# A change to a kernel

A Trainium2 kernel in Tile. Each change is traced through the code before it is run; then its result is given, and at the end why.

## The inputs

From the reference program:

~~~python
D_MODEL = 1024
BATCH = 1
SEQ = 256
DEPTH = 1
GRID_W = 64
CTX_LEN = 256
FNET_DIM = 512
FNET_GROUPS = 4
FNET_GROUP_DIM = FNET_DIM // FNET_GROUPS
HG_DIM = 512
HG_HEADS = 4
HG_HEAD_DIM = HG_DIM // HG_HEADS
HG_CHUNK = 16
D_FF = 2816
CONV_K = 3
N_MOD = 6
EPS = 1e-6
OFF_FNET = 0
OFF_Q = OFF_FNET + FNET_DIM
OFF_FF = OFF_Q + HG_DIM
OFF_FB = OFF_FF + HG_DIM
OFF_I = OFF_FB + HG_DIM
OFF_G = OFF_I + HG_DIM
OFF_GA = OFF_G + HG_DIM
OFF_GB = OFF_GA + D_MODEL
IN_DIM = OFF_GB + D_MODEL
N_MEM = 256
MIX_WIDTH = D_MODEL
POOL_WIDTH = MIX_WIDTH // 2
POOL_GROUPS = 4
POOL_GROUP_DIM = POOL_WIDTH // POOL_GROUPS
POOL_WINDOWS = (2, 4, 8, 16)
GLA_VALUE_WIDTH = MIX_WIDTH - POOL_WIDTH
GLA_KEY_WIDTH = GLA_VALUE_WIDTH // 2
GLA_HEADS = 4
GLA_DK = GLA_KEY_WIDTH // GLA_HEADS
GLA_DV = GLA_VALUE_WIDTH // GLA_HEADS
GLA_GATE_RANK = 16
GLA_GATE_NORMALIZER = 16.0
GLA_CHUNK = 64
OFF_Q_2 = POOL_WIDTH
OFF_K = OFF_Q_2 + GLA_KEY_WIDTH
OFF_V = OFF_K + GLA_KEY_WIDTH
def setup_inputs(seed=0):
    out = dict(first_inputs(seed))
    for name, value in second_inputs(seed + 1).items():
        if name != "x":
            out[name + "_2"] = value
    return out
def setup_inputs(seed=0):
    import zlib
    import numpy as np
    out = dict(_drawn_inputs(seed))
    spreads = {}
    factors = {'ctx': 3.802,
     'c_ctx': 3.253,
     'hg_lb': 8.0,
     'hg_onorm_g': 3.762,
     'ffn_conv_b': 7.614,
     'gk_b_2': 3.334,
     'gla_norm_w_2': 2.92,
     'norm_xattn_w_2': 8.0,
     'norm_mem_w_2': 6.968,
     'ffn_conv_b_2': 45.449,
     'norm_ffn_w_2': 8.0}
    for name, (base, spread) in spreads.items():
        noise = np.random.default_rng([zlib.crc32(name.encode()), seed]).standard_normal(out[name].shape)
        drawn = base * np.exp(spread * noise) if base else spread * noise
        out[name] = jnp.asarray(drawn.astype(out[name].dtype))
    for name, factor in factors.items():
        out[name] = (out[name] * factor).astype(out[name].dtype)
    return out
~~~

## The kernel

This version passes the check below. Parts that the changes do not touch are left out, as marked.

~~~python
# ... lines 1 to 3 stand in the diff
import numpy as np
import concourse.bass as bass
import concourse.tile as tile
from concourse import mybir
from concourse._compat import with_exitstack
F32 = mybir.dt.float32
F32R = mybir.dt.float32r
I8 = mybir.dt.uint8
AF = mybir.ActivationFunctionType
ALU = mybir.AluOpType
AX = mybir.AxisListType
P = 128
T = 256
D = 1024
KT = D // P
NH = 4
# ... lines 20 to 26 stand in the diff
VECS = {}
_n = 0
for _name, _w in (
    ("c", 8), ("cc", 8), ("hlb0", 4), ("hlb1", 4), ("n1g", 8), ("mng", 8), ("adab", 48),
    ("ong", 4), ("n2g", 8), ("fg", 8), ("cb1", 44), ("cw1", 44 * 9),
    ("nmg", 8), ("psc", 4), ("gkb", 2), ("gng", 1), ("nxg", 8), ("nfg", 8),
    ("cb2", 44), ("cw2", 44 * 3), ("nlg", 8),
):
    VECS[_name] = (_n, _w)
    _n += _w
NV = _n
NV0 = VECS["cb1"][0]
# ... lines 39 to 45 stand in the diff
            self.eng = eng
        def __getattr__(self, name):
            def call(*args, **kw):
                ins = getattr(self.eng, name)(*args, **kw)
                if ordered[0]:
# ... lines 51 to 57 stand in the diff
    wl_p = ctx.enter_context(tc.tile_pool(name="wlo", bufs=4))
    p8 = ctx.enter_context(tc.tile_pool(name="p8", bufs=9))
    p4 = ctx.enter_context(tc.tile_pool(name="p4", bufs=13))
    tmp = ctx.enter_context(tc.tile_pool(name="tmp", bufs=3))
    sm = ctx.enter_context(tc.tile_pool(name="sm", bufs=3))
    pa = ctx.enter_context(tc.tile_pool(name="pa", bufs=4, space=bass.MemoryType.PSUM))
    pb = ctx.enter_context(tc.tile_pool(name="pb", bufs=4, space=bass.MemoryType.PSUM))
    def bank(which="a"):
        if which == "a":
            return pa.tile([P, 512], F32, tag="a", name="psa")
        return pb.tile([P, 512], F32, tag="b", name="psb")
    def a8(name, shape=(P, KT, T), dt=F32):
        return p8.tile(list(shape), dt, tag="a8", name=name)
    def a4(name, shape=(P, NH, T), dt=F32):
        return p4.tile(list(shape), dt, tag="a4", name=name)
    def t2k(name, shape=(P, 512)):
        return tmp.tile(list(shape), F32, tag="t2", name=name, bufs=2)
    def t1k(name, shape=(P, T)):
        return tmp.tile(list(shape), F32, tag="t1", name=name, bufs=5)
    def halves(t, b, w):
        return t.rearrange("p (n two b) -> p n two b", two=2, b=b)[:, :, w, :]
    def cross(t, b, first=0):
        (_, parts), (d, _), (_, n) = t[:, first].ap[0], t.ap[1], t.ap[2]
        d = d if first == 0 else -d
        return bass.AP(t.tensor, t[:, first].offset, [list(t.ap[0]), [2 * b, n // (2 * b)], [d + b, 2], [1, b]])
    mem = a8("mem")
    vec = const.tile([P, NV], F32, name="vec")
    nc.scalar.dma_start(out=vec[:, 0:NV0], in_=a["vecs"][:, 0:NV0])
    def vc(name, i=0, n=None):
        o, w = VECS[name]
        n = w - i if n is None else n
        return vec[:, o + i:o + i + n]
    ident = const.tile([P, P], F32, name="ident")
# ... lines 91 to 97 stand in the diff
    masks = const.tile([P, 7, P], I8, name="masks")
# ... lines 99 to 120 stand in the diff
    nc.sync.dma_start(out=w[1], in_=a["wk"][0][:, 1024:])
    nc.sync.dma_start(out=sel, in_=a["sel"])
    nc.sync.dma_start(out=ident, in_=a["ident"])
    for i in (1, 2, 3):
        fetch("wk", i)
# ... lines 126 to 148 stand in the diff
        if next(turn) % 4 < deep:
            return a4("w" + kind, (P, 1024), F32R)
        pool = wh_p if kind == "h" else wl_p
        return pool.tile([P, 1024], F32R, tag="w" + kind, name="w" + kind)
    def take(name, chunk, k):
        n = where[name, chunk, k]
        split_to(n + AHEAD)
        return parts[n]
# ... lines 157 to 172 stand in the diff
                pass
    def weave(main, *sides):
        for n, _ in enumerate(main, 1):
            for side, every in sides:
                if n % every == 0:
                    next(side, None)
    def mm3(ps, lh, ll, rh, rl, start, stop, skip=False):
        te.matmul(ps, lhsT=lh, rhs=rh, start=start, stop=False, skip_group_check=skip)
        te.matmul(ps, lhsT=lh, rhs=rl, start=False, stop=False, skip_group_check=skip)
        te.matmul(ps, lhsT=ll, rhs=rh, start=False, stop=stop, skip_group_check=skip)
    def fm_tiles(name, chunks, kt, acts, evac, outer=False):
        per, i = 1024 // (kt * P), 0
        def part(ps, hi, lo, j, ah, al, k0, k1):
            for k in range(k0, k1):
                o = (j * kt + k) * P
                mm3(ps[:, :T], hi[:, o:o + P], lo[:, o:o + P], ah[:, k, :], al[:, k, :], k == 0, k == kt - 1)
        if outer:
            (ah, al), = acts
            n = 2 if per == 1 else 1
            todo = [(bank(), *take(name, c, p), j) for c in chunks[:n] for p in range(2) for j in range(per)]
            for k in range(kt):
                for ps, hi, lo, j in todo:
                    part(ps, hi, lo, j, ah, al, k, k + 1)
                yield
            for ps, hi, lo, j in todo:
                evac(i, ps[:, :T])
                i += 1
            chunks = chunks[n:]
        for c in chunks:
            for p in range(2):
                hi, lo = take(name, c, p)
                for j in range(per):
                    for n, (ah, al) in enumerate(acts):
                        ps = bank()
                        part(ps, hi, lo, j, ah, al, 0, kt)
                        evac(i, ps[:, :T]) if len(acts) == 1 else evac(i, n, ps[:, :T])
                        yield
                    i += 1
    def tm_tiles(name, chunks, acts, evac):
        banks = [bank() for _ in range(2 * len(acts))]
        k = 0
        for c in chunks:
            for p in range(2):
                hi, lo = take(name, c, p)
                for kk in range(2):
                    rh, rl = hi[:, kk * 512:(kk + 1) * 512], lo[:, kk * 512:(kk + 1) * 512]
                    for j, ps in enumerate(banks):
                        ah, al = acts[j // 2]
# ... lines 221 to 226 left out
                    yield
        for j, ps in enumerate(banks):
            evac(j, ps)
    def rstd_tm(accs, n, width):
        ps = bank("b")
        for j in range(n):
            for i, acc in enumerate(accs):
                te.matmul(ps[:, j:j + 1], lhsT=acc[:, j * P:(j + 1) * P], rhs=ones[:, 0:1],
                          start=i == 0, stop=i == len(accs) - 1)
        return rsqrt(ps, n, width)
    def rsqrt(ps, n, width):
        r = sm.tile([P, 8], F32, tag="rs", name="rs")
        v.tensor_scalar(out=r[:, :n], in0=ps[:, :n], scalar1=1.0 / width, scalar2=EPS, op0=ALU.mult, op1=ALU.add)
        q = sm.tile([P, 8], F32, tag="rq", name="rq")
        g.tensor_tensor(out=q[:, :n], in0=r[:, :n], in1=nhalf[:, :n], op=ALU.pow)
        return q
    def spread(q, cols, ps):
        for i, j in enumerate(cols):
            dg = sm.tile([P, P], F32, tag="dg", name="dg")
            v.tensor_scalar(out=dg, in0=ident, scalar1=q[:, j:j + 1], scalar2=None, op0=ALU.mult)
            te.matmul(ps[:, i * P:(i + 1) * P], lhsT=ones, rhs=dg, start=True, stop=True)
    class Sq:
        def __init__(self):
# ... lines 250 to 256 stand in the diff
            s.activation(out=q, in_=xt, func=AF.Square)
            if k == KT - 1:
                self.accs.append(q)
            else:
# ... lines 261 to 272 stand in the diff
    def hilo4(name):
        return a4(name + "h", dt=F32R), a4(name + "l", dt=F32R)
# ... lines 275 to 291 stand in the diff
                          start=i == 0, stop=i == n - 1, tile_position=(0, 32 * j))
            if i % 2 and i < n - 1:
                yield
        e = t2k("adae")
        s.copy(e, ps)
        yield
        pm = bank()
        m, nb = (8, 4) if n == 8 else (2, 2)
        for i in range(4):
            te.matmul(pm[:, m * i:m * i + m], lhsT=e[:, i * P:(i + 1) * P], rhs=sel[:, 0:8] if n == 8 else sel[:, 8:10],
                      start=True, stop=True)
        pv = pm[:, 0:4 * m].rearrange("p (i j w) -> p j i w", i=4, j=nb)
        c = slice(2 * first, 2 * first + 4 * nb)
        for w, dst in enumerate((mx, mc)[:2 if first == 0 else 1]):
# ... lines 306 to 315 stand in the diff
        spread(q, (0, 1), ps)
        r = sm.tile([P, T], F32, tag="rb", name=name, bufs=1)
        s.copy(r, ps[:, :T])
        return q, r
    lb = const.tile([P, 4], F32, name="lb")
    omlb = const.tile([P, 4], F32, name="omlb")
    mxl = const.tile([P, 4], F32, name="l0")
    v.tensor_tensor(out=mxl, in0=vc("hlb0"), in1=vc("hlb1"), op=ALU.max)
    e0 = const.tile([P, 8], F32, name="l1")
    v.tensor_tensor(out=e0[:, 0:4], in0=vc("hlb0"), in1=mxl, op=ALU.subtract)
    v.tensor_tensor(out=e0[:, 4:8], in0=vc("hlb1"), in1=mxl, op=ALU.subtract)
    e1 = const.tile([P, 8], F32, name="l2")
    s.activation(out=e1, in_=e0, func=AF.Exp)
    e2 = const.tile([P, 4], F32, name="l3")
    v.tensor_tensor(out=e2, in0=e1[:, 0:4], in1=e1[:, 4:8], op=ALU.add)
    e3 = const.tile([P, 4], F32, name="l4")
    v.reciprocal(e3, e2)
    v.tensor_tensor(out=lb, in0=e1[:, 0:4], in1=e3, op=ALU.mult)
    v.tensor_scalar(out=omlb, in0=lb, scalar1=-1.0, scalar2=1.0, op0=ALU.mult, op1=ALU.add)
    mems = hilo8("mem")
    split_to(0)
    for k in range(KT):
        gain_split_k(mem, vc("mng", k, 1), mems, k)
    kT = a8("kT")
    vM = a8("vM", (P, 2, D))
    qm, rm = [], []
    waiting = []
    def k_evac(i, ps):
        if i == 0:
            mem_sq = Sq()
            for k in range(KT):
                mem_sq.add(mem[:, k, :], k)
            waiting.append(mem_sq)
        if i == 2:
            q, r = rstd_both(waiting.pop(0), "rm")
            qm.append(q)
            rm.append(r)
        waiting.append((i, ps))
        while rm and waiting:
            i, ps = waiting.pop(0)
            v.tensor_tensor(out=kT[:, i, :], in0=ps, in1=rm[0], op=ALU.mult)
    def mem_values(half):
        return tm_tiles("wv", (2 * half, 2 * half + 1), [mems],
                        lambda j, ps: s.activation(out=vM[:, j, half * 512:(half + 1) * 512], in_=ps, func=AF.Copy,
                                                   scale=qm[0][:, j:j + 1]))
    hx, hc = [], []
    psx = bank("b")
    def stats(i, src):
        sq = Sq()
        for k in range(KT):
            sq.add(src[:, k, :], k)
        yield
        q = rstd_tm(sq.accs, 2, D)
# ... lines 369 to 392 stand in the diff
    keys, values, values2 = fm_tiles("wk", (0, 1, 2, 3), KT, [mems], k_evac), mem_values(0), mem_values(1)
    blocks, x_stats, c_stats = ada(0, 8, "b"), stats(0, x), stats(1, cx)
    step(keys, 3)
    nc.sync.dma_start(out=x, in_=a["xT"])
    fetch("wv", 1)
    fetch_ada(2)
    fetch("wv", 2)
    fetch_ada(3)
    step(keys, 2)
    v.memset(cs, 0.0)
    for i, nm in enumerate(("c", "cc")):
        sg = sm.tile([P, 8], F32, tag="csg", name="csg")
        s.activation(out=sg, in_=vc(nm), func=AF.Sigmoid)
        v.tensor_tensor(out=cs[:, :, i], in0=sg, in1=vc(nm), op=ALU.mult)
    step(keys)
    for gen, n in ((blocks, 1), (keys, 3), (values, 2), (blocks, 1), (values, 2),
                   (x_stats, 1), (values, 3), (x_stats, 1), (values, 2), (x_stats, 1), (blocks, 1)):
        step(gen, n)
    nc.sync.dma_start(out=cx, in_=a["ctxT"])
    fetch("wv", 3)
# ... lines 413 to 419 stand in the diff
    for gen, n in ((blocks, 1), (values2, 1), (c_stats, 1), (x_normed, 2)):
        step(gen, n)
    split_to(q_piece + 2)
    step(x_normed, 2)
    split_to(q_piece + 3)
    for gen, n in ((values2, 3), (x_normed, 4)):
        step(gen, n)
    tc.keep_in_program_order(nc.sync.dma_start(out=vec[:, NV0:], in_=a["vecs"][:, NV0:]))
    level = sm.tile([P, P], F32, tag="dg", name="level")
    tc.keep_in_program_order(nc.sync.dma_start(out=level, in_=a["level"]))
    for li, b in enumerate(LEVELS):
        g.tensor_scalar(out=masks[:, li, :], in0=level, scalar1=float(b), scalar2=None, op0=ALU.is_equal)
    ada_rest, ada_last = itertools.chain(ada(8, 8, "b"), ada(16, 4)), ada(20, 4)
    Q = a4("Q")
    def silu_evac(dst):
        def evac(i, ps):
            sg = t1k("sg")
            s.activation(out=sg, in_=ps, func=AF.Sigmoid)
            v.tensor_tensor(out=dst[:, i, :], in0=ps, in1=sg, op=ALU.mult)
        return evac
    queries = fm_tiles("wi", (2, 3), KT, [hx], silu_evac(Q), outer=True)
    step(queries, 8)
    step(c_normed, 8)
    run(queries)
    ordered[0] = False
    Fg, Kg = [a4("Fg", (P, 2, 2, T)) for _ in range(2)], [a4("Kg", (P, 2, 2, T)) for _ in range(2)]
    Cg, Lg = [a4("Cg", (P, 2, 2, T)) for _ in range(2)], [a4("Lg", (P, 2, 2, T)) for _ in range(2)]
    def gate_evac(d):
        def evac(h, n, ps):
            f, k = ((Fg, Kg), (Cg, Lg))[n]
            f, k = f[h // 2][:, d, h % 2, :], k[h // 2][:, d, h % 2, :]
            sg = t1k("sg")
            s.activation(out=sg, in_=ps, func=AF.Sigmoid)
            v.tensor_scalar(out=f, in0=sg, scalar1=omlb[:, h:h + 1], scalar2=lb[:, h:h + 1],
                            op0=ALU.mult, op1=ALU.add)
            v.tensor_scalar(out=k, in0=f, scalar1=-1.0, scalar2=1.0, op0=ALU.mult, op1=ALU.add)
        return evac
    weave(itertools.chain(fm_tiles("wi", (4, 5), KT, [hx, hc], gate_evac(0)),
                          fm_tiles("wi", (6, 7), KT, [hx, hc], gate_evac(1))),
          (ada_rest, 2))
    V = a8("V", (P, 4, 512))
    run(tm_tiles("wiv", (0, 1), [hx, hc], lambda j, ps: s.copy(V[:, j, :], ps)))
    rows = []
    def hgrn():
        S0 = a4("S0", (P, 2, NH, P))
        for d in range(2):
            E = a4("E")
            for h in range(NH):
# ... lines 468 to 478 stand in the diff
            Et = a4("Et", (P, 2, NH, P))
            for j in range(2):
                ps = bank("b")
                for h in range(NH):
                    te.transpose(ps[:, h * P:(h + 1) * P], E[:, h, j * P:(j + 1) * P], ident)
                s.copy(Et[:, j], ps.rearrange("p (h d) -> p h d", h=NH))
            ps = bank("b")
# ... lines 486 to 489 left out
            s.copy(S0[:, d], ps.rearrange("p (h d) -> p h d", h=NH))
            yield
        QG = [a4("QG", (P, 2, 2, T)) for _ in range(2)]
        KS = a4("KS")
        for hp in range(2):
            hs = slice(2 * hp, 2 * hp + 2)
            for d in range(2):
                v.tensor_tensor(out=QG[hp][:, 1 - d], in0=Q[:, hs], in1=Fg[hp][:, d], op=ALU.mult)
            v.tensor_tensor(out=KS[:, hs], in0=Kg[hp][:, 0], in1=Kg[hp][:, 1], op=ALU.add)
        Ad = a4("Ad", (P, NH, 2, P))
        At = a4("At", (P, NH, 2, P))
        for hp in range(2):
            ps = bank("b").rearrange("p (h j t) -> p h j t", h=2, j=2)
# ... lines 503 to 556 left out
        for h in range(NH):
            o = o_ps[h // 2][:, (h % 2) * T:(h % 2) * T + T]
            hs = slice(h * P, (h + 1) * P)
# ... lines 560 to 566 left out
    def readout(rows, ng, gate, hi, lo):
        sq = a4("rosq")
# ... lines 569 to 612 left out
    weave(itertools.chain(
# ... lines 614 to 617 left out
        fm_tiles("wi", (8, 9), KT, [hx], silu_evac(G)),
        fourier()), (recur, 2), (ada_rest, 5))
    run(ada_rest)
    run(recur)
# ... lines 622 to 624 left out
    readout(rows, lambda h: vc("ong", h, 1), G, lambda h: ybs[0][:, h, :], lambda h: ybs[1][:, h, :])
    mh, ml = hilo8("m")
    def gb_evac(i, ps):
        t = t1k("gbt")
        v.tensor_tensor(out=t, in0=ps, in1=GB[:, i, :], op=ALU.mult)
        v.tensor_tensor(out=t, in0=t, in1=GA[:, i, :], op=ALU.add)
        split(t, mh[:, i, :], ml[:, i, :])
    run(fm_tiles("wb", (0, 1), NH, [ybs], gb_evac))
    x1 = a8("x1")
    sq1 = Sq()
    def res_evac(dst, src, gain, after):
        def evac(i, ps):
            if gain is None:
                v.tensor_tensor(out=dst[:, i, :], in0=ps, in1=src[:, i, :], op=ALU.add)
            else:
                v.scalar_tensor_tensor(out=dst[:, i, :], in0=ps, scalar=gain(i), in1=src[:, i, :],
                                       op0=ALU.mult, op1=ALU.add)
# ... lines 642 to 681 stand in the diff
                o = i * P
                te.matmul(dn[i], lhsT=dh[:, o:o + P], rhs=gh, start=j == 0 and i % 2 == 0, stop=False,
                          skip_group_check=True)
# ... lines 685 to 703 stand in the diff
            return vc("cw1", f * 9 + i, 1)
# ... lines 705 to 735 stand in the diff
    gm2, pw = gp[:, 0], gp[:, 1]
    nc.sync.dma_start(out=gm2, in_=a["pool1"])
# ... lines 738 to 744 stand in the diff
    g.tensor_tensor(out=qr[:, 0:2], in0=q1[:, 0:2], in1=nhalf[:, 0:2], op=ALU.pow)
    v.tensor_tensor(out=q1[:, 2:4], in0=qr[:, 0:2], in1=qr[:, 0:2], op=ALU.mult)
    v.tensor_tensor(out=q1[:, 2:4], in0=ps[:, :, 1], in1=q1[:, 2:4], op=ALU.mult)
    v.tensor_scalar(out=q1[:, 2:4], in0=q1[:, 2:4], scalar1=1.0 / D, scalar2=EPS, op0=ALU.mult, op1=ALU.add)
# ... lines 749 to 779 stand in the diff
    yg = a4("yg", (P, 1024))[:, 0:512]
    for i in range(2):
        v.tensor_scalar(out=yg[:, i * T:(i + 1) * T], in0=ps[:, i * T:(i + 1) * T], scalar1=vc("gkb", i, 1), scalar2=None,
                        op0=ALU.add)
    tt = a4("yt", (P, 1024))
    t1, t2 = tt[:, 0:512], tt[:, 512:1024]
    s.activation(out=t1, in_=yg, func=AF.Abs)
    s.activation(out=t1, in_=t1, func=AF.Exp, scale=-1.0)
    s.activation(out=t1, in_=t1, func=AF.Ln, bias=1.0)
    v.scalar_tensor_tensor(out=t1, in0=yg, scalar=0.0, in1=t1, op0=ALU.min, op1=ALU.subtract)
    s.activation(out=t1, in_=t1, func=AF.Tanh, scale=1.0 / 32.0)
    v.tensor_scalar(out=t2, in0=t1, scalar1=-1.0, scalar2=1.0, op0=ALU.mult, op1=ALU.add)
    v.reciprocal(yg, t2)
    GT = a4("GT", (P, 4 * T))
    Gd = GT[:, 0:2 * T].rearrange("p (i t) -> p i t", i=2)
    v.scalar_tensor_tensor(out=Gd.rearrange("p i t -> p (i t)"), in0=t1, scalar=1.0, in1=yg, op0=ALU.add, op1=ALU.mult)
    V2, P2, R2 = a4("V2", (P, 2, 512)), a4("P2", (P, 2, 512)), a4("R2")
    rows = []
    def gla(Tg):
        QG = a4("QG", (P, 2, 2, T))
        KG = a4("KG", (P, 1024))[:, 0:512].rearrange("p (i t) -> p i t", i=2)
# ... lines 801 to 818 left out
        for li, b in enumerate(LEVELS):
# ... lines 820 to 827 left out
            dst = A2.rearrange("p i j r (n two b) -> p (i j r) n two b", two=2, b=b)[:, :, :, 1, :]
            src = ps.rearrange("p i j (r n b) -> p (i j r) n b", r=2, b=b)
# ... lines 830 to 845 left out
        ps = bank("b").rearrange("p (i r t) -> p i r t", i=2, r=2)
# ... lines 847 to 851 left out
        for h in range(NH):
            i, r = h // 2, h % 2
            o = o_ps[h // 2][:, (h % 2) * T:(h % 2) * T + T]
            hs = slice(h * P, (h + 1) * P)
# ... lines 856 to 882 left out
        tm_tiles("wv2", (0, 1), [(xh, xl)],
                 lambda j, ps: s.activation(out=V2[:, j, :], in_=ps, func=AF.Copy, scale=q2[:, j:j + 1])),
        tm_tiles("wp2", (0, 1), [(xh, xl)],
                 lambda j, ps: s.activation(out=P2[:, j, :], in_=ps, func=AF.Copy, scale=q2[:, j:j + 1])),
        fm_tiles("wr2", (0, 1), KT, [(xh, xl)], r2_evac),
# ... lines 888 to 890 left out
    x3 = a8("x3")
# ... lines 892 to 894 left out
    _, r3 = rstd_both(sq3, "r3")
    qT = a8("qT")
    ch, cl = hilo8("c")
    def attend(h):
        ps = bank("b").rearrange("p (j m) -> p j m", j=2)
# ... lines 900 to 905 left out
        nm = sm.tile([P, 2], F32, tag="snm", name="snm")
        v.tensor_scalar(out=nm, in0=m, scalar1=-0.0625, scalar2=None, op0=ALU.mult)
        e = t2k("pe", (P, 2, T))
        sums = sm.tile([P, 2], F32, tag="ssum", name="ssum")
        for j in range(2):
            s.activation(out=e[:, j, :], in_=ps[:, j, :], func=AF.Exp, scale=0.0625, bias=nm[:, j:j + 1],
                         accum_out=sums[:, j:j + 1])
        ri = sm.tile([P, 2], F32, tag="sri", name="sri")
        v.reciprocal(ri, sums)
        for j in range(2):
            v.tensor_scalar(out=e[:, j, :], in0=e[:, j, :], scalar1=ri[:, j:j + 1], scalar2=None, op0=ALU.mult)
        pt = bank("b").rearrange("p (k t) -> p k t", k=2)
# ... lines 918 to 922 left out
        for d in range(2):
            po = bank("b")
# ... lines 925 to 927 left out
            split(po[:, :T], ch[:, 2 * h + d, :], cl[:, 2 * h + d, :])
    def q_evac(i, ps):
        v.tensor_tensor(out=qT[:, i, :], in0=ps, in1=r3, op=ALU.mult)
        if i % 2 == 1:
# ... lines 932 to 959 stand in the diff
    s.copy(r5, ps5[:, :T])
    for k in (0, 6, 1, 2, 7, 3, 4, 5):
        if k < 6:
            v.tensor_tensor(out=y[:, k, :], in0=y[:, k, :], in1=ps5[:, :T], op=ALU.mult)
# ... lines 964 to 971 left out
def _fm(w):
    k, n = w.shape
    kt, nt = k // P, n // P
    per = CH // (kt * P)
    t = w.reshape(kt, P, nt // per, per, P).transpose(2, 1, 3, 0, 4)
    return _c(t.reshape(nt // per, P, CH))
# ... lines 978 to 981 left out
def _up(w):
    t = w.reshape(KT, P, 2, NF, P).transpose(3, 1, 2, 0, 4)
# ... lines 984 to 1022 left out
def layout(i):
    i = {k: np.asarray(v) for k, v in i.items()}
    w_in, w2 = i["w_in"][0], i["w_in_2"][0]
    cols = {
# ... lines 1027 to 1036 left out
    wg = np.zeros((D, P), np.float32)
# ... lines 1038 to 1069 left out
~~~

## The check

Each version is built for the chip and then run in the instruction-level simulator with its race detector on. The run must end, and the outputs must be finite and agree with the reference within bounds. A version can fail by a data race, a semaphore race, a deadlock, NaN or inf, wrong values, a read of memory that it has not written, or a refusal by the build. The simulator fills memory that was never written with NaN and refuses most reads of bytes that still belong to an earlier tile. Tile gives a tile its slot at its first write; tiles of one tag take their slots in the order in which the code first writes them, while other ready work may be reordered; a deadlock over slots is found when the kernel is built.

## Change 1, to the kernel above

~~~diff
--- before.py
+++ after.py
@@ -1,3 +1,4 @@
+import functools
 import itertools
 import math
 from contextlib import ExitStack
@@ -20,7 +21,7 @@
 FF = 2816
 NF = FF // P
 CH = 2048
-LAG = 2
+LAG = 3
 AHEAD = 2
 EPS = 1e-6
 LEVELS = (1, 2, 4, 8, 16, 32, 64)
@@ -39,7 +40,6 @@
 @with_exitstack
 def model(ctx: ExitStack, tc: tile.TileContext, a: dict, out: bass.AP):
     nc = tc.nc
-    g = nc.gpsimd
     ordered = [True]
     class Engine:
         def __init__(self, eng):
@@ -51,7 +51,7 @@
                     tc.keep_in_program_order(ins)
                 return ins
             return call
-    v, s, te = Engine(nc.vector), Engine(nc.scalar), Engine(nc.tensor)
+    v, s, te, g = Engine(nc.vector), Engine(nc.scalar), Engine(nc.tensor), Engine(nc.gpsimd)
     const = ctx.enter_context(tc.tile_pool(name="const", bufs=1))
     wr_p = ctx.enter_context(tc.tile_pool(name="wraw", bufs=6))
     wh_p = ctx.enter_context(tc.tile_pool(name="whi", bufs=4))
@@ -91,7 +91,7 @@
     sel = const.tile([P, 10], F32, name="sel")
     ones = const.tile([P, P], F32, name="ones")
     v.memset(ones, 1.0)
-    zero = const.tile([P, T], F32, name="zero")
+    zero = const.tile([P, 1], F32, name="zero")
     v.memset(zero, 0.0)
     nhalf = const.tile([P, 8], F32, name="nhalf")
     v.memset(nhalf, -0.5)
@@ -99,22 +99,20 @@
     x = a8("x")
     cx = a8("cx")
     fetched = {}
-    def raw_chunk(name, i, n=2, place=None):
-        if (name, i) in fetched:
-            return fetched.pop((name, i))
-        ws = []
-        for k in range(n):
-            w = place() if place else wr_p.tile([P, 1024], F32, tag="wr", name="wr")
-            nc.sync.dma_start(out=w, in_=a[name][i][:, k * 1024:(k + 1) * 1024])
-            ws.append(w)
-        return ws
-    def fetch(name, i):
-        fetched[name, i] = raw_chunk(name, i)
+    def raw(name, i, k, place=None):
+        if (name, i, k) in fetched:
+            return fetched.pop((name, i, k))
+        w = place() if place else wr_p.tile([P, 1024], F32, tag="wr", name="wr")
+        nc.sync.dma_start(out=w, in_=a[name][i][:, k * 1024:(k + 1) * 1024])
+        return w
+    def fetch(name, i, place=None):
+        for k in range(2):
+            fetched[name, i, k] = raw(name, i, k, place)
     def fetch_ada(nb):
         for r in range(2):
-            fetched["ada", nb * 2 + r] = raw_chunk("ada", nb * 2 + r, place=lambda: a4("ada", (P, 1024)))
+            fetch("ada", nb * 2 + r, lambda: a4("ada", (P, 1024)))
     w = [wr_p.tile([P, 1024], F32, tag="wr", name="wr") for _ in range(2)]
-    fetched["wk", 0] = w
+    fetched["wk", 0, 0], fetched["wk", 0, 1] = w
     nc.sync.dma_start(out=w[0], in_=a["wk"][0][:, 0:1024])
     for k in range(0, KT, 2):
         nc.sync.dma_start(out=mem[:, k:k + 2, :], in_=a["memT"][:, k:k + 2, :])
@@ -126,23 +124,23 @@
     fetch_ada(0)
     fetch("wv", 0)
     fetch_ada(1)
-    def fm_plan(name, chunks, n=2, deep=0):
-        return [(name, c, k, deep, v) for c in chunks for k in range(n)]
-    def ffn_plan(up, down, lo_up, lo_dn):
+    def fm_plan(name, chunks, n=2, deep=0, eng=v):
+        return [(name, c, k, deep, eng) for c in chunks for k in range(n)]
+    def ffn_plan(up, down, lo_up, lo_dn, first=()):
         p = []
         for j in range(NF + LAG):
             if j < NF:
-                p += [(up, j, k, 2, lo_up[k]) for k in range(2)]
-            if j >= LAG and (j - LAG) % 2 == 0:
-                p += [(down, (j - LAG) // 2, k, 2, lo_dn[k]) for k in range(2)]
+                p += [(up, j, k, 2, first[j][k] if j < len(first) else lo_up[k]) for k in range(2)]
+            if j >= LAG:
+                p.append((down, (j - LAG) // 2, (j - LAG) % 2, 2, lo_dn))
         return p
     plan = (
         fm_plan("wk", range(4)) + fm_plan("wv", range(4)) + fm_plan("wi", (2, 3), deep=4) + fm_plan("wi", (4, 5, 6, 7)) + fm_plan("wiv", (0, 1))
         + fm_plan("wi", (10, 11, 12, 13, 14, 15, 16, 17, 8, 9, 0, 1)) + fm_plan("wa", (0, 1)) + fm_plan("wb", (0, 1))
-        + fm_plan("wo", range(4)) + ffn_plan("up1", "dn1", (v, g), (g, g)) + fm_plan("wg", (0,), 1)
-        + fm_plan("wqk", (0, 1)) + fm_plan("wv2", (0, 1)) + fm_plan("wp2", (0, 1)) + fm_plan("wr2", (0, 1))
+        + fm_plan("wo", range(4)) + ffn_plan("up1", "dn1", (v, g), g, ((v, v), (g, g))) + fm_plan("wqk", (0, 1), deep=2, eng=g)
+        + fm_plan("wg", (0,), 1, eng=g) + fm_plan("wv2", (0, 1)) + fm_plan("wp2", (0, 1)) + fm_plan("wr2", (0, 1))
         + fm_plan("wo2", range(4)) + fm_plan("wq", range(4)) + fm_plan("wxo", range(4))
-        + ffn_plan("up2", "dn2", (v, v), (v, v)))
+        + ffn_plan("up2", "dn2", (v, v), v))
     where = {p[:3]: i for i, p in enumerate(plan)}
     parts, turn = [], itertools.count()
     def part_tile(kind, deep):
@@ -157,16 +155,11 @@
     def split_to(n):
         while len(parts) <= min(n, len(plan) - 1):
             nm, c, kk, deep, eng = plan[len(parts)]
-            w = raw_chunk(nm, c, 1 if nm == "wg" else 2) if kk == 0 else rest.pop()
-            if kk == 0 and len(w) == 2:
-                rest.append(w[1])
-            if kk == 0:
-                w = w[0]
+            w = raw(nm, c, kk)
             hi, lo = part_tile("h", deep), part_tile("l", deep)
             s.activation(out=hi, in_=w, func=AF.Copy)
             eng.tensor_tensor(out=lo, in0=w, in1=hi.bitcast(F32), op=ALU.subtract)
             parts.append((hi, lo))
-    rest = []
     def run(*gens):
         for gen in gens:
             for _ in gen:
@@ -250,7 +243,7 @@
             self.accs = []
         def add(self, xt, k):
             if not self.accs:
-                self.accs.append(sm.tile([P, T], F32, tag="sqa", name="sqa", bufs=2))
+                self.accs.append(sm.tile([P, T], F32, tag="sqa", name="sqa", bufs=1))
                 s.activation(out=self.accs[0], in_=xt, func=AF.Square)
                 return
             q = t1k("sq")
@@ -261,12 +254,15 @@
                 v.tensor_tensor(out=self.accs[0], in0=self.accs[0], in1=q, op=ALU.add)
     class SqSum:
         def __init__(self, cols, n):
-            self.ps, self.cols, self.n = bank(), cols, n
-        def add(self, xt, k):
-            q = t1k("sq")
-            s.activation(out=q, in_=xt, func=AF.Square)
+            self.cols, self.n, self.q = cols, n, {}
+        def square(self, xt, k):
+            self.q[k] = t1k("sq")
+            s.activation(out=self.q[k], in_=xt, func=AF.Square)
+        def add(self, k):
+            if k == 0:
+                self.ps = bank("b")
             for j in range(2):
-                te.matmul(self.ps[:, j * self.n:(j + 1) * self.n], lhsT=q[:, j * P:(j + 1) * P], rhs=self.cols(k),
+                te.matmul(self.ps[:, j * self.n:(j + 1) * self.n], lhsT=self.q[k][:, j * P:(j + 1) * P], rhs=self.cols(k),
                           start=k == 0 and j == 0, stop=k == KT - 1, skip_group_check=True)
     def hilo8(name):
         return a8(name + "h", dt=F32R), a8(name + "l", dt=F32R)
@@ -275,17 +271,13 @@
     def split(src, hi, lo):
         s.activation(out=hi, in_=src, func=AF.Copy)
         v.tensor_tensor(out=lo, in0=src, in1=hi.bitcast(F32), op=ALU.subtract)
-    def mod_split(t, shift, hs, k):
-        s.activation(out=hs[0][:, k, :], in_=t, func=AF.Identity, bias=shift)
-        v.scalar_tensor_tensor(out=hs[1][:, k, :], in0=t, scalar=shift, in1=hs[0][:, k, :].bitcast(F32),
-                               op0=ALU.add, op1=ALU.subtract)
     cs = const.tile([P, 8, 32], F32, name="cs")
     mx = const.tile([P, 48], F32, name="mx")
     mc = const.tile([P, 16], F32, name="mc")
     def ada(first, n, which="a"):
         ps = bank(which)
         for i in range(n):
-            w = raw_chunk("ada", first + i)
+            w = [raw("ada", first + i, k) for k in range(2)]
             for j in range(4):
                 k = i if n == 8 else i + 4 * (j // 2)
                 te.matmul(ps[32 * j:32 * j + 32, :], lhsT=cs[:, k, :], rhs=w[j // 2][:, j % 2 * 512:j % 2 * 512 + 512],
@@ -306,10 +298,14 @@
             v.tensor_tensor(out=dst[:, c].rearrange("p (j i) -> p j i", j=nb), in0=pv[:, :, :, w],
                             in1=vc("adab", 2 * first, 4 * nb).rearrange("p (j i) -> p j i", j=nb), op=ALU.add)
         yield
-    def gain_split_k(src, gain, hs, k):
+    def gain_hi(src, gain, hs, k):
         s.activation(out=hs[0][:, k, :], in_=src[:, k, :], func=AF.Copy, scale=gain)
+    def gain_lo(src, gain, hs, k):
         v.scalar_tensor_tensor(out=hs[1][:, k, :], in0=src[:, k, :], scalar=gain,
                                in1=hs[0][:, k, :].bitcast(F32), op0=ALU.mult, op1=ALU.subtract)
+    def gain_split_k(src, gain, hs, k):
+        gain_hi(src, gain, hs, k)
+        gain_lo(src, gain, hs, k)
     def rstd_both(sq, name):
         q = rstd_tm(sq.accs, 2, D)
         ps = bank("b")
@@ -369,24 +365,27 @@
         yield
         spread(q, (0, 1), psx[:, i * T:(i + 1) * T])
         yield
-    def normed(i, src, m, hs):
+    def normed(src, r, gain, shift, hs, splits={}):
+        t = {}
+        def scale(k):
+            t[k] = t1k("xn")
+            v.scalar_tensor_tensor(out=t[k], in0=src[:, k, :], scalar=gain[:, k:k + 1], in1=r[:, :T], op0=ALU.mult, op1=ALU.mult)
+        scale(0)
+        scale(1)
+        for k in range(KT):
+            s.activation(out=hs[0][:, k, :], in_=t[k], func=AF.Identity, bias=shift[:, k:k + 1])
+            if k + 2 < KT:
+                scale(k + 2)
+            v.scalar_tensor_tensor(out=hs[1][:, k, :], in0=t[k], scalar=shift[:, k:k + 1],
+                                   in1=hs[0][:, k, :].bitcast(F32), op0=ALU.add, op1=ALU.subtract)
+            if k in splits:
+                split_to(splits[k])
+            yield
+    def first_normed(i, src, m, hs):
         hs += hilo8("h")
         aa = const.tile([P, 8], F32, name="a1%d" % i)
         v.scalar_tensor_tensor(out=aa, in0=m[:, 8:16], scalar=1.0, in1=vc("n1g"), op0=ALU.add, op1=ALU.mult)
-        t = {}
-        def scale(k):
-            t[k] = t1k("xn")
-            v.scalar_tensor_tensor(out=t[k], in0=src[:, k, :], scalar=aa[:, k:k + 1], in1=psx[:, i * T:(i + 1) * T],
-                                   op0=ALU.mult, op1=ALU.mult)
-        scale(0)
-        scale(1)
-        for k in range(KT):
-            s.activation(out=hs[0][:, k, :], in_=t[k], func=AF.Identity, bias=m[:, k:k + 1])
-            if k + 2 < KT:
-                scale(k + 2)
-            v.scalar_tensor_tensor(out=hs[1][:, k, :], in0=t[k], scalar=m[:, k:k + 1],
-                                   in1=hs[0][:, k, :].bitcast(F32), op0=ALU.add, op1=ALU.subtract)
-            yield
+        yield from normed(src, psx[:, i * T:(i + 1) * T], aa, m, hs)
     def step(gen, n=1):
         for _ in range(n):
             next(gen, None)
@@ -413,7 +412,7 @@
     for gen, n in ((values2, 4), (c_stats, 1)):
         step(gen, n)
     q_piece = where["wi", 2, 0]
-    x_normed, c_normed = normed(0, x, mx, hx), normed(1, cx, mc, hc)
+    x_normed, c_normed = first_normed(0, x, mx, hx), first_normed(1, cx, mc, hc)
     for gen, n in ((blocks, 1), (values2, 1), (c_stats, 1)):
         step(gen, n)
     split_to(q_piece + 1)
@@ -468,11 +467,11 @@
                 fx = Cg[h // 2][:, d, h % 2, :]
                 if d == 0:
                     v.memset(E[:, h, T - 1:T], 1.0)
-                    v.tensor_tensor_scan(E[:, h, 0:T - 1][:, ::-1], fx[:, 1:T][:, ::-1], zero[:, 0:T - 1],
+                    v.tensor_tensor_scan(E[:, h, 0:T - 1][:, ::-1], fx[:, 1:T][:, ::-1], zero.to_broadcast([P, T - 1]),
                                          1.0, ALU.mult, ALU.add)
                 else:
                     v.memset(E[:, h, 0:1], 1.0)
-                    v.tensor_tensor_scan(E[:, h, 1:T], fx[:, 0:T - 1], zero[:, 0:T - 1], 1.0, ALU.mult, ALU.add)
+                    v.tensor_tensor_scan(E[:, h, 1:T], fx[:, 0:T - 1], zero.to_broadcast([P, T - 1]), 1.0, ALU.mult, ALU.add)
             for hp in range(2):
                 e = E[:, 2 * hp:2 * hp + 2, :]
                 v.tensor_tensor(out=e, in0=e, in1=Lg[hp][:, d], op=ALU.mult)
@@ -642,40 +641,56 @@
             for f in after:
                 f(dst[:, i, :], i)
         return evac
-    run(fm_tiles("wo", (0, 1, 2, 3), KT, [(mh, ml)], res_evac(x1, x, lambda i: mx[:, 16 + i:17 + i], [sq1.add]), outer=True))
-    run(ada_last)
+    outs = fm_tiles("wo", (0, 1, 2, 3), KT, [(mh, ml)], res_evac(x1, x, lambda i: mx[:, 16 + i:17 + i], [sq1.add]), outer=True)
+    step(outs, 10)
+    split_to(where["up1", 0, 1])
+    ordered[0] = True
     a2 = const.tile([P, 8], F32, name="a2")
     v.scalar_tensor_tensor(out=a2, in0=mx[:, 32:40], scalar=1.0, in1=vc("n2g"), op0=ALU.add, op1=ALU.mult)
+    run(outs)
+    step(ada_last)
     q1 = rstd_tm(sq1.accs, 2, D)
+    step(ada_last)
     ps1 = bank("b")
     spread(q1, (0, 1), ps1)
-    fh, fl = hilo8("f")
-    for k in range(KT):
-        t = t1k("nt")
-        v.scalar_tensor_tensor(out=t, in0=x1[:, k, :], scalar=a2[:, k:k + 1], in1=ps1[:, :T], op0=ALU.mult, op1=ALU.mult)
-        mod_split(t, mx[:, 24 + k:25 + k], (fh, fl), k)
-    def ffn(up, down, ah, al, conv, dst, src, gain, after, end=()):
+    fs = hilo8("f")
+    normed1 = normed(x1, ps1, a2, mx[:, 24:32], fs, {1: where["up1", 1, 0], 3: where["up1", 1, 1]})
+    step(normed1)
+    run(ada_last, normed1)
+    fh, fl = fs
+    def ffn(up, down, ah, al, conv, ready):
         dps = [bank("b") for _ in range(4)]
         dn = [dps[i // 2][:, (i % 2) * T:(i % 2) * T + T] for i in range(KT)]
-        def up_pairs(js):
-            todo = [(bank(), *take(up, j, w), w * NF + j) for j in js for w in range(2)]
-            todo = [todo] if js[0] == 0 else [todo[:1], todo[1:]]
-            z = []
-            for tiles in todo:
+        pending = []
+        def up_pair(j):
+            tiles = [(bank(), *take(up, j, w)) for w in range(2)]
+            for some in [tiles] if j == 0 else [tiles[:1], tiles[1:]]:
                 for k in range(KT):
-                    for ps, hi, lo, f in tiles:
+                    for ps, hi, lo in some:
                         mm3(ps[:, :T], hi[:, k * P:(k + 1) * P], lo[:, k * P:(k + 1) * P], ah[:, k, :], al[:, k, :],
                             k == 0, k == KT - 1)
-                z += [conv(ps[:, :T], f) for ps, hi, lo, f in tiles]
-            gs = []
-            for z0, z1 in zip(z[0::2], z[1::2]):
-                s.activation(out=z0, in_=z0, func=AF.Silu)
-                v.tensor_tensor(out=z0, in0=z0, in1=z1, op=ALU.mult)
-                gh = tmp.tile([P, T], F32R, tag="gh", name="gh")
-                gl = tmp.tile([P, T], F32R, tag="gl", name="gl")
-                split(z0, gh, gl)
-                gs.append((gh, gl))
-            return gs
+            gh = tmp.tile([P, T], F32R, tag="gh", name="gh", bufs=4)
+            gl = tmp.tile([P, T], F32R, tag="gl", name="gl", bufs=4)
+            z0, taps0 = conv(tiles[0][0][:, :T], j)
+            z1, taps1 = conv(tiles[1][0][:, :T], NF + j)
+            finish_high()
+            for n, (tap0, tap1) in enumerate(zip(taps0, taps1)):
+                tap0()
+                tap1()
+                if n == 1:
+                    finish_low()
+            split_to(where[up, j + 2, 1] + (j + 2 >= LAG) if j + 2 < NF else len(parts) + 2 + (j == NF - 1))
+            s.activation(out=z0, in_=z0, func=AF.Silu)
+            v.tensor_tensor(out=z0, in0=z0, in1=z1, op=ALU.mult)
+            pending.append((z0, gh, gl))
+            return gh, gl
+        def finish_high():
+            for z, gh, gl in pending:
+                s.activation(out=gh, in_=z, func=AF.Copy)
+        def finish_low():
+            while pending:
+                z, gh, gl = pending.pop()
+                v.tensor_tensor(out=gl, in0=z, in1=gh.bitcast(F32), op=ALU.subtract)
         def down_part(j, gh, gl):
             dh, dl = take(down, j // 2, j % 2)
             for i in range(KT):
@@ -685,19 +700,20 @@
                 te.matmul(dn[i], lhsT=dh[:, o:o + P], rhs=gl, start=False, stop=False, skip_group_check=True)
                 te.matmul(dn[i], lhsT=dl[:, o:o + P], rhs=gh, start=False, stop=j == NF - 1 and i % 2 == 1,
                           skip_group_check=True)
+                yield i
         gs = []
         for j in range(NF):
-            gs += up_pairs((j,))
+            gs.append(up_pair(j))
             if j >= LAG:
-                down_part(j - LAG, *gs[j - LAG])
-        for j in range(NF - LAG, NF):
-            down_part(j, *gs[j])
-        ev = res_evac(dst, src, gain, after)
-        for i in range(KT):
-            ev(i, dn[i])
-        for f in end:
-            for i in range(KT):
-                f(dst[:, i, :], i)
+                run(down_part(j - LAG, *gs[j - LAG]))
+        finish_high()
+        finish_low()
+        for j in range(NF - LAG, NF - 1):
+            run(down_part(j, *gs[j]))
+        for i in down_part(NF - 1, *gs[-1]):
+            if i % 2:
+                ready(i - 1, dn[i - 1])
+                ready(i, dn[i])
     def conv1(ps, f):
         acc = t1k("cv")
         def w(i):
@@ -705,31 +721,31 @@
         s.activation(out=acc, in_=ps, func=AF.Identity, scale=w(4), bias=vc("cb1", f, 1))
         z3 = ps.rearrange("p (r c) -> p r c", c=64)
         a3 = acc.rearrange("p (r c) -> p r c", c=64)
-        for dr in (-1, 0, 1):
-            for dc in (-1, 0, 1):
-                if dr == 0 and dc == 0:
-                    continue
-                ro, ri, nr = max(0, -dr), max(0, dr), 4 - abs(dr)
-                co, ci, ncl = max(0, -dc), max(0, dc), 64 - abs(dc)
-                o = a3[:, ro:ro + nr, co:co + ncl]
-                v.scalar_tensor_tensor(out=o, in0=z3[:, ri:ri + nr, ci:ci + ncl], scalar=w((dr + 1) * 3 + dc + 1),
-                                       in1=o, op0=ALU.mult, op1=ALU.add)
-        return acc
+        def tap(dr, dc):
+            ro, ri, nr = max(0, -dr), max(0, dr), 4 - abs(dr)
+            co, ci, ncl = max(0, -dc), max(0, dc), 64 - abs(dc)
+            o = a3[:, ro:ro + nr, co:co + ncl]
+            v.scalar_tensor_tensor(out=o, in0=z3[:, ri:ri + nr, ci:ci + ncl], scalar=w((dr + 1) * 3 + dc + 1),
+                                   in1=o, op0=ALU.mult, op1=ALU.add)
+        return acc, [functools.partial(tap, dr, dc) for dr in (-1, 0, 1) for dc in (-1, 0, 1) if dr or dc]
     xr = a8("xr")
     fg2 = const.tile([P, KT, 2], F32, name="fg2")
     v.memset(fg2, 1.0)
     v.tensor_tensor(out=fg2[:, :, 1], in0=vc("fg"), in1=vc("fg"), op=ALU.mult)
-    sums = []
-    def both_sums(xt, k):
-        if k == 0:
-            sums.append(SqSum(lambda k: fg2[:, k, :], 2))
-        sums[0].add(xt, k)
+    sums = SqSum(lambda k: fg2[:, k, :], 2)
     fm_ = const.tile([P, 8], F32, name="fm")
     v.tensor_tensor(out=fm_, in0=vc("fg"), in1=vc("nmg"), op=ALU.mult)
     xs = hilo8("xs")
     xh, xl = xs
-    ffn("up1", "dn1", fh, fl, conv1, xr, x1, lambda i: mx[:, 40 + i:41 + i],
-        [lambda _, i: gain_split_k(xr, fm_[:, i:i + 1], xs, i), both_sums])
+    def ready1(i, ps):
+        v.scalar_tensor_tensor(out=xr[:, i, :], in0=ps, scalar=mx[:, 40 + i:41 + i], in1=x1[:, i, :],
+                               op0=ALU.mult, op1=ALU.add)
+        gain_hi(xr, fm_[:, i:i + 1], xs, i)
+        sums.square(xr[:, i, :], i)
+        if i > 0:
+            gain_lo(xr, fm_[:, i - 1:i], xs, i - 1)
+    ffn("up1", "dn1", fh, fl, conv1, ready1)
+    gain_lo(xr, fm_[:, 7:8], xs, 7)
     gm1 = a4("poolm")
     nc.sync.dma_start(out=gm1, in_=a["pool0"])
     gp = a4("gp", (P, 2, NH, P))
@@ -738,7 +754,23 @@
     nc.sync.dma_start(out=pw, in_=a["pw"])
     gk = t1k("gk", (16, T))
     nc.sync.dma_start(out=gk, in_=a["gk"])
-    ps = sums[0].ps[:, 0:4].rearrange("p (j two) -> p j two", two=2)
+    QK = a4("QK")
+    Q2, K2 = QK[:, 0:2], QK[:, 2:4]
+    r2 = sm.tile([P, T], F32, tag="rb", name="r2", bufs=1)
+    def scaled(dst):
+        def evac(i, ps):
+            v.tensor_tensor(out=dst(i), in0=ps, in1=r2, op=ALU.mult)
+        return evac
+    def qk_evac(i, ps):
+        if i < 2:
+            v.scalar_tensor_tensor(out=Q2[:, i, :], in0=ps, scalar=0.125, in1=r2, op0=ALU.mult, op1=ALU.mult)
+        else:
+            v.tensor_tensor(out=K2[:, i - 2, :], in0=ps, in1=r2, op=ALU.mult)
+    qk = fm_tiles("wqk", (0, 1), KT, [xs], qk_evac, outer=True)
+    for k in range(KT):
+        step(qk)
+        sums.add(k)
+    ps = sums.ps[:, 0:4].rearrange("p (j two) -> p j two", two=2)
     q1 = sm.tile([P, 8], F32, tag="rs", name="q1")
     v.tensor_scalar(out=q1[:, 0:2], in0=ps[:, :, 0], scalar1=1.0 / D, scalar2=EPS, op0=ALU.mult, op1=ALU.add)
     qr = sm.tile([P, 8], F32, tag="rq", name="qr")
@@ -749,31 +781,22 @@
     q2 = sm.tile([P, 8], F32, tag="rq", name="q2")
     g.tensor_tensor(out=q2[:, 0:2], in0=q1[:, 2:4], in1=nhalf[:, 0:2], op=ALU.pow)
     v.tensor_tensor(out=q2[:, 0:2], in0=q2[:, 0:2], in1=qr[:, 0:2], op=ALU.mult)
+    hi, lo = take("wg", 0, 0)
+    psg = bank("b")
+    for k in range(KT):
+        mm3(psg[:, :T], hi[:, k * P:(k + 1) * P], lo[:, k * P:(k + 1) * P], xh[:, k, :], xl[:, k, :], k == 0, k == KT - 1)
     ps = bank("b")
     spread(q2, (0, 1), ps)
+    s.copy(r2, ps[:, :T])
+    glT = t1k("glT", (16, T))
+    v.tensor_tensor(out=glT, in0=psg[0:16, :T], in1=r2[0:16, :], op=ALU.mult)
+    run(qk)
+    ordered[0] = False
     spread(qr, (0, 1), ps[:, T:])
-    r2 = sm.tile([P, T], F32, tag="rb", name="r2", bufs=1)
-    s.copy(r2, ps[:, :T])
     x2 = a8("x2")
     for k in range(KT):
         v.scalar_tensor_tensor(out=x2[:, k, :], in0=xr[:, k, :], scalar=vc("fg", k, 1), in1=ps[:, T:],
                                op0=ALU.mult, op1=ALU.mult)
-    def scaled(dst):
-        def evac(i, ps):
-            v.tensor_tensor(out=dst(i), in0=ps, in1=r2, op=ALU.mult)
-        return evac
-    glT = t1k("glT", (16, T))
-    hi, lo = take("wg", 0, 0)
-    ps = bank("a")
-    for k in range(KT):
-        mm3(ps[:, :T], hi[:, k * P:(k + 1) * P], lo[:, k * P:(k + 1) * P], xh[:, k, :], xl[:, k, :], k == 0, k == KT - 1)
-    v.tensor_tensor(out=glT, in0=ps[0:16, :T], in1=r2[0:16, :], op=ALU.mult)
-    QK = a4("QK")
-    Q2, K2 = QK[:, 0:2], QK[:, 2:4]
-    def q2_evac(i, ps):
-        v.scalar_tensor_tensor(out=Q2[:, i, :], in0=ps, scalar=0.125, in1=r2, op0=ALU.mult, op1=ALU.mult)
-    run(fm_tiles("wqk", (0,), KT, [(xh, xl)], q2_evac),
-        fm_tiles("wqk", (1,), KT, [(xh, xl)], scaled(lambda i: K2[:, i, :])))
     ps = bank("b")
     for i in range(2):
         te.matmul(ps[:, i * T:(i + 1) * T], lhsT=gk[:, i * P:(i + 1) * P], rhs=glT, start=True, stop=True)
@@ -932,28 +955,33 @@
             attend(i // 2)
     run(fm_tiles("wq", (0, 1, 2, 3), KT, [ys], q_evac, outer=True))
     x4 = a8("x4")
-    fs = hilo8("fs")
+    us = hilo8("u")
     sq4 = Sq()
-    run(fm_tiles("wxo", (0, 1, 2, 3), KT, [(ch, cl)], res_evac(x4, x3, None, [lambda _, i: gain_split_k(x4, vc("nfg", i, 1), fs, i), sq4.add]), outer=True))
-    fh, fl = fs
+    run(fm_tiles("wxo", (0, 1, 2, 3), KT, [(ch, cl)], res_evac(x4, x3, None, [lambda _, i: gain_split_k(x4, vc("nfg", i, 1), us, i), sq4.add]), outer=True))
+    uh, ul = us
     _, r4 = rstd_both(sq4, "r4")
     def conv2(ps, f):
         z, acc = t1k("cz"), t1k("cv")
         v.tensor_tensor(out=z, in0=ps, in1=r4, op=ALU.mult)
         s.activation(out=acc, in_=z, func=AF.Identity, scale=vc("cw2", f * 3 + 2, 1), bias=vc("cb2", f, 1))
-        for i, d in ((1, 1), (0, 2)):
+        def tap(i):
+            d = 2 - i
             v.scalar_tensor_tensor(out=acc[:, d:], in0=z[:, 0:T - d], scalar=vc("cw2", f * 3 + i, 1), in1=acc[:, d:],
                                    op0=ALU.mult, op1=ALU.add)
-        return acc
-    x5 = a8("x5")
-    sums, y = [], a8("y")
-    def last_sum(xt, k):
-        if k == 0:
-            sums.append(SqSum(lambda k: ones[:, 0:1], 1))
-        sums[0].add(xt, k)
-    ffn("up2", "dn2", fh, fl, conv2, x5, x4, None, [last_sum],
-        [lambda xt, k: s.activation(out=y[:, k, :], in_=xt, func=AF.Copy, scale=vc("nlg", k, 1))])
-    q5 = rsqrt(sums[0].ps, 2, D)
+        return acc, [functools.partial(tap, i) for i in (1, 0)]
+    x5, y = a8("x5"), a8("y")
+    sums = SqSum(lambda k: ones[:, 0:1], 1)
+    def ready2(i, ps):
+        v.tensor_tensor(out=x5[:, i, :], in0=ps, in1=x4[:, i, :], op=ALU.add)
+        sums.square(x5[:, i, :], i)
+        if i > 2:
+            sums.add(i - 3)
+    ffn("up2", "dn2", uh, ul, conv2, ready2)
+    for k in range(KT - 3, KT):
+        sums.add(k)
+    for k in range(KT):
+        s.activation(out=y[:, k, :], in_=x5[:, k, :], func=AF.Copy, scale=vc("nlg", k, 1))
+    q5 = rsqrt(sums.ps, 2, D)
     ps5 = bank("b")
     spread(q5, (0, 1), ps5)
     r5 = t1k("r5")
~~~

### Trace

1. Hunks in order.
- `import functools`; `LAG` 2→3.
- `g` is wrapped in `Engine`, so gpsimd follows program order while `ordered[0]` holds.
- `zero` shrinks to [P,1].
- `raw`/`fetch` work per 1024-column piece, on tags `wr` and `a4`.
- Plan: one `down` piece per j, `wqk` before `wg`, new lo engines.
- `sqa` bufs 2→1.
- `SqSum` is split into `square` (tag `t1`) and `add` (bank b).
- `gain_hi`/`gain_lo`, shared `normed`, broadcast scan operand.
- The `wo` tail is reordered under `ordered`.
- `ffn`: deferred gh/gl (bufs 4), taps as closures, `ready` callbacks.
- `wqk` runs in outer form, interleaved with `sums.add`; `psg` takes bank b.
- The second FFN gets the same form, unordered.

2. Names and keys. `fetched["wk", 0, 0], fetched["wk", 0, 1] = w` matches `raw`'s triple key. `ada` reads `raw("ada", first + i, k)`, the key written by `fetch`. `fm_plan(..., eng=v)` is evaluated after `v` exists. `down` entries `(j-LAG)//2, (j-LAG)%2` equal the key of `take(down, j // 2, j % 2)`. `wg` has one piece, k=0. Keys close.

3. Space. gh and gl each gain one 1 KiB slot (+2 KiB); `zero` and `sqa` give back about 1 KiB each. Growth is nil.

4. `sqa` with one slot: do two sums overlap? The memory sum is written at keys step 1 and read by `rstd_both` at i==2, step 3. `x_stats` starts later and reads in its second step, before `c_stats` starts. `sq1` follows, then `sq3`, `sq4`. The lifetimes are disjoint.

5. Scan operand: `zero.to_broadcast([P, T - 1])` is a step-0 read of one initialised column, with the same start partition as the other input. Whether an omitted line still slices `zero` wider cannot be seen.

6. The `wo` tail. `a2` reads `mx[:, 32:40]`, written by `ada(16, 4)` (c = 32:40), complete after `run(ada_rest)`. Shift 24:32 comes from `ada(8, 8)` (16:32). `ready1` reads 40:48 from `ada_last`, finished by `run(ada_last, normed1)`. `ada(20,4)` yields after i=1, after the copy, and at its end, so two steps plus `run` exhaust it. The early split of up1 0,0 and 0,1 needs at most one low-pool slot, that of the fifth `wo` piece, consumed at outs step 9.

7. Weight slots in the FFN. Number pieces up j = 3j, 3j+1 and down j-3 = 3j+2 (with the first three j shorter). With deep=2 the pieces alternate between p4 and the 4-slot pools, so pool piece n needs piece n-8 consumed. `split_to(where[up, j + 2, 1] + (j + 2 >= LAG))` reaches 3j+8, which needs 3j: up j,0, whose matmuls stand above in the same `up_pair`. At j=20 three pieces are added (down 19, 20, 21 = 66..68), needing at most 60, up 20,0. At j=21 four are added, 69..72, all of `wqk`, needing at most 64, up 21,1. Both are already issued. In p4 at most about 8 of 13 slots hold pieces.

8. gh/gl: tile j is first written in `up_pair(j+1)`, or after the loop for j=21, and read by `down_part(j)` in trip j+3, or after the loop for the last three. At most three or four live at once, against bufs 4. Is any gh read before its write? `down_part(21)` comes after the trailing `finish_high(); finish_low()`. `finish_low` runs at n==1; conv1 has 8 taps and conv2 has 2, so it always runs.

9. t1 slots, five. conv1: pending z0 plus two accumulators, 3. conv2: pending, cz0, cv0, cz1, cv1: exactly 5, and the pending one is freed by `finish_low`, which needs no sixth tile. It fits.

10. Suspicion: `ready1` squares eight t1 tiles, but `sums.add` comes only after the FFN. Under `ordered`, does scalar stall for ever? Squares 0..4 fill the five slots; square 5 waits for `add(0)` on TensorE. Ahead of `add(0)` in TensorE order stand down 21's matmuls for i=6,7 (gh 21 and weights already produced) and qk k=0. The latter needs `xs` hi[0] (before square 0), lo[0] (VectorE, emitted at i=1) and the four `wqk` pieces. By step 7 all four were split in `up_pair(21)`, before any `ready`. The splits added by the qk takes are `wg` and the first `wv2` piece; they stand after square 7 on scalar and qk does not need them. `add(1)` then frees square 6, `add(2)` square 7; qk k=1,2 need only hi/lo 1 and 2. No cycle.

11. Bank for `sums.ps`: the four b banks belong to `dps`. `dps[0]` is released once `ready1(0)` and `ready1(1)` read it on VectorE; these wait only on TensorE. `gk` takes a t1 slot freed by a later add, and nothing qk needs lies behind that DMA: `wqk` raws were issued at j=21. This closes too.

12. PSUM reads: `ready` runs on odd i only, after both halves of the shared bank have their last matmul, so TensorE no longer writes that bank. The Trainium skill warns that two engines in one bank × quadrant collide; the pairing `if i % 2` plus tile dependencies keep them apart. In `SqSum.add`, `start` only at k==0, j==0 follows the skill's rule that one `first_mm` clears the bank and later columns find clear bits.

13. qk: four a banks stay open through eight yields; `psg` uses b, so no fifth a bank is asked for. `r2` is written by `s.copy(r2, ps[:, :T])` before `glT` and before `run(qk)` evacuates. `K2[:, i - 2, :]` maps i=2,3 to 0,1. `take` order now agrees with the plan: `wqk`, then `wg`. `wv2`'s second piece needs a `wqk` slot freed after k=7, already issued.

14. Second FFN: square i=3 then `add(0)`, at most four t1 tiles live; `add(0)`'s bank comes from dps[0] after `ready2(0)`, `ready2(1)`. The last three adds follow. `split_to` past the end is bounded by `len(plan) - 1`. Taps i=1→d=1 and i=0→d=2 match the removed pairs.

15. Values: the eight conv1 taps, the gain splits and modulation compute the same expressions. GpSimd takes only SBUF operands.

16. Weighing: no fault was met. The riskiest new access is the sixth square in `ready1`; the prior split of all four `wqk` pieces by `len(parts) + 2 + (j == NF - 1)` closes it. Remaining doubt is unseen uses of `zero` and slot pressure in omitted lines. The forecast is that the version will pass.

Verdict before the run: it passes the check (chance of passing: 84 in 100).

### Result

The version passed the check.

## Why change 1 passed

A near version deadlocked:

~~~text
DeadlockException: Deadlock detected!
Tile wr_6564 (needed by I-6565, InstDMACopy from kernel.py::106) is waiting for a slot of tag 'wr' (without tag= or offset=, a tile's tag is its name) of pool 'wraw' (bufs=6); all of that tag's slots are held by wr_6271, wr_6278, wr_6285, wr_6414, wr_6497, wr_6536.
Tile sq_6240 (needed by I-6241, InstActivation from kernel.py::49) is waiting for a slot of tag 't1' of pool 'tmp' (bufs=5); all of that tag's slots are held by sq_6204, sq_6208, sq_6219, sq_6224, sq_6235.
If the tiles on a line above must be live at the same time, raise bufs= for their tag or give some of them another tag.
  line 1089, in kernel: with tile.TileContext(nc) as tc:
~~~

From that version to this one (the hunks that bear on the fault; 2 others are left out):

~~~diff
--- before.py
+++ after.py
@@ -670,22 +670,25 @@
                         mm3(ps[:, :T], hi[:, k * P:(k + 1) * P], lo[:, k * P:(k + 1) * P], ah[:, k, :], al[:, k, :],
                             k == 0, k == KT - 1)
-            (z0, taps0), (z1, taps1) = [conv(ps[:, :T], w * NF + j) for w, (ps, _, _) in enumerate(tiles)]
+            gh = tmp.tile([P, T], F32R, tag="gh", name="gh", bufs=4)
+            gl = tmp.tile([P, T], F32R, tag="gl", name="gl", bufs=4)
+            z0, taps0 = conv(tiles[0][0][:, :T], j)
+            z1, taps1 = conv(tiles[1][0][:, :T], NF + j)
+            finish_high()
             for n, (tap0, tap1) in enumerate(zip(taps0, taps1)):
-                if n == 1:
-                    low_parts()
                 tap0()
                 tap1()
-            n = where[up, 0, 0]
-            split_to(where[up, j + 2, 1] + (j + 2 >= LAG) if j + 2 < NF else len(parts) + 2)
-            gh = tmp.tile([P, T], F32R, tag="gh", name="gh", bufs=4)
-            gl = tmp.tile([P, T], F32R, tag="gl", name="gl", bufs=4)
+                if n == 1:
+                    finish_low()
+            split_to(where[up, j + 2, 1] + (j + 2 >= LAG) if j + 2 < NF else len(parts) + 2 + (j == NF - 1))
             s.activation(out=z0, in_=z0, func=AF.Silu)
             v.tensor_tensor(out=z0, in0=z0, in1=z1, op=ALU.mult)
-            s.activation(out=gh, in_=z0, func=AF.Copy)
-            todo.append((gl, z0, gh))
+            pending.append((z0, gh, gl))
             return gh, gl
-        def low_parts():
-            while todo:
-                gl, z, gh = todo.pop()
+        def finish_high():
+            for z, gh, gl in pending:
+                s.activation(out=gh, in_=z, func=AF.Copy)
+        def finish_low():
+            while pending:
+                z, gh, gl = pending.pop()
                 v.tensor_tensor(out=gl, in0=z, in1=gh.bitcast(F32), op=ALU.subtract)
         def down_part(j, gh, gl):
~~~

The tightest place is `ready1` under program order. It writes eight squares to tag `t1` (`bufs=5`), while `sums.add(0)`, which frees the first, follows the first `step(qk)` on TensorE. The sixth square therefore blocks ScalarE until qk k=0 has run, and k=0 multiplies all four `wqk` pieces. Their `hi` copies must precede that sixth square on ScalarE.

`len(parts) + 2 + (j == NF - 1)` ensures that. Counting from up1's first piece as 0, the FFN has 66 pieces (44 up, 22 down), so `wqk` is 66..69. The j=20 trip ends with 66 parts; `split_to` includes its argument, so j=21 adds four, 66..69.

The near version's `len(parts) + 2` added three, 66..68. Piece 69 was then split only by a qk `take`, behind squares 5 to 7. In the message `sq_6240` waits while five `sq` tiles hold `t1`. That is likely square 5; the message does not name piece 69's copy. The `wr` line is likely raw pieces stuck behind the same stalled ScalarE.

The rule comes from the code, `keep_in_program_order` plus five slots, and the message confirms it. The later `gh` copies read `z0`, which is itself a `t1` tile, but in the message all five `t1` slots are held by `sq` tiles, so moving those copies is not what cured this stall.

On a chip. No chip run of this version is shown, and a pass in the simulator leaves that open.

The trace in hindsight. The forecast was right. Step 10 decided it, with step 7's count of four pieces added at j=21, and step 16 named the very line that separates the two versions. Step 7's labels run three above a count from 0, yet its distances of eight pieces hold. Its "about 8 of 13" for p4 was an estimate, and the doubt about other uses of `zero` (steps 5 and 16) rested on left-out lines; the pass settles both for the build and the simulator. The near run shows that the stall feared in step 10 is real once one piece is split late.

To carry over. When engines are held to program order and a producer writes more tiles than its tag has slots, list everything that stands before the first freeing instruction, and check, counting inclusive bounds, that none of its inputs is issued behind the blocked write.
